# A change to a kernel

A Trainium2 kernel in Tile. Each change is traced through the code before it is run; then its result is given, and at the end why.

## The inputs

From the reference program:

~~~python
D_MODEL = 1024
BATCH = 1
SEQ = 512
DEPTH = 2
GRID_W = 64
CTX_LEN = 256
N_EVEN = (DEPTH + 1) // 2
N_ODD = DEPTH // 2
HEAD_DIM = 64
BLK = 128
A_HEADS = 4
A_DIM = 128
A_WIDTH = A_HEADS * A_DIM
A_CHUNK = 64
B_HEADS = 8
B_KV = 2
B_WIN = 128
C_HEADS = 8
C_KV = 2
D_HEADS = 8
NA_ROWS = 8
NA_COLS = 16
MIX_WIDTH = A_WIDTH + B_HEADS * HEAD_DIM
D_FF = 2816
ROPE_THETA = 10000.0
EPS = 1e-6
NEG = -1e30
EVEN_SPLITS = (A_WIDTH, A_WIDTH, A_WIDTH, A_WIDTH, 4 * A_HEADS, B_HEADS * HEAD_DIM, B_KV * HEAD_DIM, B_KV * HEAD_DIM)
ODD_SPLITS = (C_HEADS * HEAD_DIM, C_KV * HEAD_DIM, C_KV * HEAD_DIM, D_HEADS * HEAD_DIM, D_HEADS * HEAD_DIM, D_HEADS * HEAD_DIM)
EVEN_COLS = sum(EVEN_SPLITS)
ODD_COLS = sum(ODD_SPLITS)
kernel_name = 'hybrid_mlstm_swa_gqa_natten_prefix'
f32 = jnp.float32
_drawn_inputs = setup_inputs
def setup_inputs(seed: int = 0) -> dict:
    key = jax.random.key(seed)
    ks = jax.random.split(key, 24)
    nrm = lambda k, shape, s: jax.random.normal(k, shape, f32) * s
    D = D_MODEL
    gk = jax.random.split(ks[13], 4)
    mlstm_gate_b = jnp.concatenate([
        nrm(gk[0], (N_EVEN, A_HEADS), 0.1),
        3.0 + 3.0 * jax.random.uniform(gk[1], (N_EVEN, A_HEADS), f32),
        nrm(gk[2], (N_EVEN, A_HEADS), 0.1),
        3.0 + 3.0 * jax.random.uniform(gk[3], (N_EVEN, A_HEADS), f32)], axis=-1)
    return {
        'x': nrm(ks[0], (BATCH, SEQ, D), 1.0),
        'c': nrm(ks[1], (BATCH, D), 1.0),
        'ctx': nrm(ks[2], (BATCH, CTX_LEN, D), 1.0),
        'c_ctx': nrm(ks[3], (D,), 1.0),
        'ada_w': nrm(ks[4], (DEPTH, D, 6 * D), 0.3 * D ** -0.5),
        'ada_b': nrm(ks[5], (DEPTH, 6 * D), 0.02),
        'norm_g': 1.0 + nrm(ks[6], (DEPTH, 2, D), 0.02),
        'w_out': nrm(ks[7], (DEPTH, MIX_WIDTH, D), MIX_WIDTH ** -0.5),
        'ffn_up': nrm(ks[8], (DEPTH, D, 2 * D_FF), D ** -0.5),
        'ffn_conv_w': nrm(ks[9], (DEPTH, 3, 2 * D_FF), 3 ** -0.5),
        'ffn_conv_b': nrm(ks[10], (DEPTH, 2 * D_FF), 0.02),
        'ffn_down': nrm(ks[11], (DEPTH, D_FF, D), D_FF ** -0.5),
        'even_w_in': nrm(ks[12], (N_EVEN, D, EVEN_COLS), D ** -0.5),
        'mlstm_gate_b': mlstm_gate_b,
        'mlstm_head_g': 1.0 + nrm(ks[14], (N_EVEN, A_WIDTH), 0.02),
        'swa_qk_g': 1.0 + nrm(ks[15], (N_EVEN, 2, HEAD_DIM), 0.02),
        'swa_sink': nrm(ks[16], (N_EVEN, B_HEADS), 0.5),
        'odd_w_in': nrm(ks[17], (N_ODD, D, ODD_COLS), D ** -0.5),
        'gqa_qk_g': 1.0 + nrm(ks[18], (N_ODD, 2, HEAD_DIM), 0.02),
        'na_qk_g': 1.0 + nrm(ks[19], (N_ODD, 2, HEAD_DIM), 0.02),
        'na_rpb': nrm(ks[20], (N_ODD, D_HEADS, 2 * NA_ROWS - 1, 2 * NA_COLS - 1), 0.5),
    }
def setup_inputs(seed=0):
    import zlib
    import numpy as np
    out = dict(_drawn_inputs(seed))
    spreads = {}
    factors = {'norm_g': 8.0,
     'ffn_conv_b': 8.0,
     'mlstm_head_g': 8.0,
     'swa_qk_g': 8.0,
     'swa_sink': 8.0,
     'gqa_qk_g': 8.0,
     'na_qk_g': 8.0,
     'na_rpb': 8.0}
    for name, (base, spread) in spreads.items():
        noise = np.random.default_rng([zlib.crc32(name.encode()), seed]).standard_normal(out[name].shape)
        drawn = base * np.exp(spread * noise) if base else spread * noise
        out[name] = jnp.asarray(drawn.astype(out[name].dtype))
    for name, factor in factors.items():
        out[name] = (out[name] * factor).astype(out[name].dtype)
    return out
~~~

## The kernel

This version passes the check below. Parts that the changes do not touch are left out, as marked.

~~~python
from contextlib import ExitStack
import concourse.bass as bass
import concourse.tile as tile
from concourse import mybir
F32 = mybir.dt.float32
F32R = mybir.dt.float32r
I32 = mybir.dt.int32
AF = mybir.ActivationFunctionType
ALU = mybir.AluOpType
AX = mybir.AxisListType
PSUM = bass.MemoryType.PSUM
DRAM = bass.MemoryType.DRAM
P = 128
KT = 8
LAT = 512
CTX = 256
TOK = LAT + CTX
NLT = LAT // P
NTT = TOK // P
DFF_T = 22
NEG = -1e30
EPS = 1e-6
GROUPS = ((0, 8), (8, 15), (15, 22))
# ... lines 24 to 26 left out
BF = (2, 1, 1, 1, 3, 2)
PACE1, PACE, WP = 2.2, 2.5, 0.55
AHEAD = 2
PVUP = 300
MP = ((1, 2), (1, 3), (1, 4), (1, 5))
ORDER = mybir.DependencyInfo(mybir.DependencyClass.NoSync, mybir.DependencyReason.DATA)
AFTER = mybir.DependencyInfo(mybir.DependencyClass.Sync, mybir.DependencyReason.DATA)
class Net:
    def __init__(self, tc, ctx, d, out, dbg=None):
# ... lines 36 to 38 left out
        self.cst = en(tc.tile_pool(name="cst", bufs=1))
        self.res = en(tc.tile_pool(name="res", bufs=1))
        self.stg = en(tc.tile_pool(name="stg", bufs=1))
        self.dram = en(tc.tile_pool(name="dram", bufs=1, space=DRAM))
        self.ps = en(tc.tile_pool(name="ps", bufs=1, space=PSUM))
# ... lines 44 to 50 left out
    def n(self, s):
        self.uid += 1
        return f"{s}_{self.uid}"
    def pool(self, name, es, bufs=1, side=None):
        return es.enter_context(self.tc.tile_pool(name=name, bufs=bufs, reuse_waits="tile", side=side))
    def psum(self, tag, cols=512):
        bufs = {"s": 2, "t": 2, "mm": 1, "o": 1}[tag]
        return self.ps.tile([P, 1024 if tag == "s" else 512], F32, tag=tag, bufs=bufs, name=self.n(tag))
    def mmps(self):
        self.mmi += 1
        return self.psum(self.mmtags[self.mmi % len(self.mmtags)])
    def show(self, name, ap):
        if self.dbg and name in self.dbg:
            self.nc.sync.dma_start(self.dbg[name], ap)
    def load(self, name, shape, src):
        t = self.cst.tile(shape, F32, name=name)
        self.nc.sync.dma_start(t, src)
        return t
    def constants0(self):
        nc, d, cst = self.nc, self.d, self.cst
        self.cT = self.load("cT", [P, KT, 2], d["cT"])
        self.adab = self.load("adab", [P, 2, 48], d["adab"])
        self.normg = self.load("normg", [P, 4, KT], d["normg"])
        self.ident = cst.tile([P, P], F32, name="ident")
        nc.gpsimd.memset(self.ident, 1.0)
        nc.gpsimd.affine_select(self.ident, self.ident, pattern=[[1, P]], base=0, channel_multiplier=-1,
                                compare_op=ALU.is_equal, fill=0.0)
        self.pick = cst.tile([P, 2, 2], F32, name="pick")
        v = self.ident.rearrange("p (a q x) -> p a q x", a=2, q=2)[:, :, :, 0:2]
        nc.vector.tensor_tensor(self.pick, v[:, 0], v[:, 1], op=ALU.add)
        self.ones = cst.tile([P, 1], F32, name="ones")
        nc.gpsimd.memset(self.ones, 1.0)
        self.sc = cst.tile([P, KT, 32], F32, name="sc")
        nc.vector.memset(self.sc, 0.0)
        nc.scalar.activation(self.sc[:, :, 0:2], self.cT, AF.Silu)
        self.mod = [cst.tile([P, 48, 2], F32, name=f"mod{l}") for l in range(2)]
        self.avec = [[cst.tile([P, KT, 2], F32, name=f"avec{l}{i}") for i in range(2)] for l in range(2)]
    def constants(self):
        nc, d, load = self.nc, self.d, self.load
        self.headg = load("headg", [P, 4], d["headg"])
        self.gateb = load("gateb", [P, 16], d["gateb"].to_broadcast([P, 16]))
        self.sink = load("sink", [P, 8], d["sink"].to_broadcast([P, 8]))
        self.qkg = load("qkg", [P, 3, 2, 64], d["qkg"].to_broadcast([P, 384]).rearrange("p (a b c) -> p a b c", a=3, b=2))
        self.convw = load("convw", [P, 2, 3, 44], d["convw"])
        self.convb = load("convb", [P, 2, 44], d["convb"])
        self.cos = load("cos", [P, NLT, 64], d["cos"])
        self.sin = load("sin", [P, NLT, 64], d["sin"])
    def rsqrt(self, pool, ss, n, scale):
        nc = self.nc
        ms = pool.tile([P, n], F32, tag="rs_ms", bufs=2, name=self.n("ms"))
        y = pool.tile([P, n], F32, tag="rs_y", bufs=2, name=self.n("y"))
        t = pool.tile([P, n], F32, tag="rs_t", bufs=2, name=self.n("rt"))
        nc.vector.tensor_scalar(ms, ss, scale, EPS, op0=ALU.mult, op1=ALU.add)
        yi = y.bitcast(I32)
        nc.vector.tensor_scalar(yi, ms.bitcast(I32), 1, None, op0=ALU.logical_shift_right)
        nc.vector.tensor_scalar(yi, yi, -1.0, float(0x5F3759DF), op0=ALU.mult, op1=ALU.add)
        for _ in range(3):
            nc.vector.tensor_tensor(t, y, y, op=ALU.mult)
            nc.vector.scalar_tensor_tensor(t, t, -0.5, ms, op0=ALU.mult, op1=ALU.mult)
            nc.vector.scalar_tensor_tensor(y, t, 1.5, y, op0=ALU.add, op1=ALU.mult)
        return y
    def raw(self):
        return self.stg.tile([P, 1024], F32, tag="raw", bufs=WR, name=self.n("raw"))
    def wchunk(self, src, cols, keep=None):
        nc = self.nc
        raw = self.raw()
        new = keep or (lambda tag: self.stg.tile([P, 1024], F32R, tag=tag, bufs=WH, name=self.n(tag)))
        hi, lo = new("whi"), new("wlo")
        self.lead = nc.sync.dma_start(raw[:, :cols], src).ins.name
        nc.scalar.activation(hi[:, :cols], raw[:, :cols], AF.Copy)
        nc.gpsimd.tensor_tensor(lo[:, :cols], raw[:, :cols], hi[:, :cols], op=ALU.subtract)
        self.due = self.due + self.pace if self.work else 0.0
        while self.work and self.due >= 1.0:
            self.due -= 1.0
            self.step()
        return hi, lo
    def step(self):
        try:
            next(self.work[0])
        except StopIteration:
            self.work.pop(0)
    def flush(self):
        while self.work:
            self.step()
    def mm3(self, W, streams):
        nc = self.nc
        nk = len(W)
        for k, (wh, wl) in enumerate(W):
            for ps, hh, hl in streams:
                nc.tensor.matmul(ps, wh, hh(k), start=(k == 0), stop=False, skip_group_check=True)
            for ps, hh, hl in streams:
                nc.tensor.matmul(ps, wh, hl(k), start=False, stop=False, skip_group_check=True)
            for ps, hh, hl in streams:
                nc.tensor.matmul(ps, wl, hh(k), start=False, stop=(k == nk - 1), skip_group_check=True)
    def ada_round(self, l, r, pool, tag="o"):
        nc, d = self.nc, self.d
        acc = self.psum(tag)
        for k in range(KT):
            for h in range(2):
                raw = self.raw()
                dma = nc.sync.dma_start(raw, d["ada"][l, r, k, h])
                self.tc.add_manual_dep(dma.ins, self.lead, ORDER)
                for q in (2 * h, 2 * h + 1):
# ... lines 154 to 157 left out
        sb = pool.tile([P, 512], F32, tag="ada", bufs=1, name=self.n("adasb"))
        nc.vector.tensor_copy(sb, acc)
        tp = self.psum("t")
        for i in range(4):
            nc.tensor.transpose(tp[:, i * P:(i + 1) * P], sb[:, i * P:(i + 1) * P], self.ident)
        nc.vector.tensor_tensor(
            self.mod[l][:, r * 16:(r + 1) * 16, :].rearrange("p (q i) s -> p q i s", q=4),
            tp.rearrange("p (i q x) -> p q i x", q=4, x=32)[:, :, :, 0:2],
            self.adab[:, l, r * 16:(r + 1) * 16].rearrange("p (q i) -> p q i", q=4).unsqueeze(3).to_broadcast([P, 4, 4, 2]),
            op=ALU.add)
# ... lines 168 to 173 left out
    def ada_load(self, j, pool):
        raws = []
        for g in range(2):
            raw = pool.tile([P, 1024], F32, tag="raw0", bufs=RB0, name=self.n("raw")) if g else self.raw()
            self.nc.sync.dma_start(raw, self.d["ada0"][j, g].rearrange("p k c -> p (k c)"))
            raws.append(raw)
        return raws
    def ada_first(self, j, raws, pool):
        nc = self.nc
        acc = self.psum("t")
        for k in range(KT):
            for q in range(2):
                r = 64 * (k % 2) + 32 * q
                nc.tensor.matmul(acc[r:r + 32, :P], self.sc[:, k, :], raws[k // 4][:, (k % 4) * 256 + q * P:(k % 4) * 256 + q * P + P],
                                 start=(k < 2), stop=(k >= KT - 2), skip_group_check=True)
        sb = pool.tile([P, P], F32, tag="ada0", bufs=2, name=self.n("ada0"))
        nc.vector.tensor_copy(sb, acc[:, :P])
        tp = self.psum("t")
        nc.tensor.matmul(tp[:, 0:4], sb, self.pick.rearrange("p q s -> p (q s)"), start=True, stop=True)
        nc.vector.tensor_tensor(self.mod[0][:, 0:16, :].rearrange("p (a j) s -> p a j s", a=2)[:, :, j, :],
                                tp[:, 0:4].rearrange("p (q s) -> p q s", s=2),
                                self.adab[:, 0, 0:16].rearrange("p (a j) -> p a j", a=2)[:, :, j].unsqueeze(2).to_broadcast([P, 2, 2]),
                                op=ALU.add)
        nc.vector.tensor_scalar(self.avec[0][0][:, j, :], self.mod[0][:, 8 + j, :], 1.0, self.normg[:, 0, j:j + 1],
                                op0=ALU.add, op1=ALU.mult)
    def modcol(self, l, part, j, s):
        return self.mod[l][:, part * 8 + j, s:s + 1]
    def sq_acc(self, pool, acc, x, first, pool_add=False):
        nc = self.nc
        if first:
            nc.scalar.activation(acc, x, AF.Square)
        else:
            n = x.shape[-1]
            sq = pool.tile([P, 512], F32, tag="sq", bufs=self.nb[0], name=self.n("sq"))
            nc.scalar.activation(sq[:, :n], x, AF.Square)
            (nc.gpsimd if pool_add else nc.vector).tensor_tensor(acc, acc, sq[:, :n], op=ALU.add)
    def norm_stat(self, pool, *accs, tags=("t", "t")):
        nc = self.nc
        tp = self.psum(tags[0])
        at, nt = [], 0
        for acc, n in accs:
            at.append(nt)
            for t in range(n // P):
                nc.tensor.matmul(tp[:, nt:nt + 1], acc[:, t * P:(t + 1) * P], self.ones, start=True, stop=True)
                nt += 1
        y = self.rsqrt(pool, tp[:, :nt], nt, 1.0 / 1024)
        rbs = []
        for (acc, n), t0 in zip(accs, at):
            bp = self.psum(tags[1])
            for t in range(n // P):
                nc.tensor.matmul(bp[:, t * P:(t + 1) * P], y[:, t0 + t:t0 + t + 1].to_broadcast([P, P]), self.ident, start=True, stop=True)
            rb = pool.tile([P, 512], F32, tag="rb", bufs=2, name=self.n("rb"))
            nc.scalar.activation(rb[:, :n], bp[:, :n], AF.Copy)
            rbs.append(rb)
        return rbs
    def norm_tile(self, pool, l, i, j, X, rb, t0, n, s, hh, hl, o0):
        nc = self.nc
        tm = pool.tile([P, 512], F32, tag="ntmp", bufs=self.nb[1], name=self.n("ntmp"))
        a, b, c = tm[:, :n], X[:, j, t0:t0 + n], rb[:, :n]
        if (l, i, n) == (1, 0, LAT):
            a, b, c = a.rearrange("p (c r) -> p r c", r=8), b.rearrange("p (r c) -> p r c", r=8), c.rearrange("p (r c) -> p r c", r=8)
        nc.vector.scalar_tensor_tensor(a, b, self.avec[l][i][:, j, s:s + 1], c, op0=ALU.mult, op1=ALU.mult)
        sh = self.modcol(l, 3 * i, j, s)
        nc.scalar.activation(hh[:, j, o0:o0 + n], tm[:, :n], AF.Identity, bias=sh)
        nc.vector.scalar_tensor_tensor(hl[:, j, o0:o0 + n], tm[:, :n], sh, hh[:, j, o0:o0 + n], op0=ALU.add, op1=ALU.subtract)
    def norm_apply(self, pool, l, i, X, acc, t0, n, s, hh, hl, o0):
        rb, = self.norm_stat(pool, (acc, n))
        for j in range(KT):
            self.norm_tile(pool, l, i, j, X, rb, t0, n, s, hh, hl, o0)
    def htiles(self):
        r = self.res
        return (r.tile([P, KT, LAT], F32R, tag="hlh", name=self.n("hlh")), r.tile([P, KT, LAT], F32R, tag="hll", name=self.n("hll")),
                r.tile([P, KT, CTX], F32R, tag="hch", name=self.n("hch")), r.tile([P, KT, CTX], F32R, tag="hcl", name=self.n("hcl")))
    def chunks(self, blk, ncols, ksplit, keep=None):
        W = []
        for (k0, k1) in ksplit:
            hi, lo = self.wchunk(blk[:, k0:k1, :].rearrange("p k c -> p (k c)"), (k1 - k0) * ncols, keep)
            for k in range(k1 - k0):
                W.append((hi[:, k * ncols:(k + 1) * ncols], lo[:, k * ncols:(k + 1) * ncols]))
        return W
    def gemm_set(self, W, ncols, ts, H, evac):
        nc = self.nc
        for k in range(KT):
            for t, ps in ts:
                hh, hl, o = (H[0], H[1], t * P) if t < NLT else (H[2], H[3], (t - NLT) * P)
                a, b = hh[:, k, o:o + P], hl[:, k, o:o + P]
                nc.tensor.matmul(ps[:, :ncols], a, W[k][0], start=(k == 0), stop=False, skip_group_check=True)
                nc.tensor.matmul(ps[:, :ncols], a, W[k][1], start=False, stop=False, skip_group_check=True)
                nc.tensor.matmul(ps[:, :ncols], b, W[k][0], start=False, stop=(k == KT - 1), skip_group_check=True)
        for t, ps in ts:
            evac(t, ps[:, :ncols])
    def gemm_tok(self, blk, ncols, ksplit, tiles, H, evac):
        W = self.chunks(blk, ncols, ksplit)
        for t in tiles:
            self.gemm_set(W, ncols, [(t, self.mmps())], H, evac)
    def wide(self):
        s2 = [self.psum("s") for _ in range(2)]
        return [(t, s2[t // 2][:, t % 2 * 512:t % 2 * 512 + 512]) for t in range(NLT)]
    K2 = ((0, 4), (4, 8))
    def gate_rows(self, GI, GF, pool, cols):
        nc = self.nc
        NC = NTT
        def row(nm, zero=False):
            t = pool.tile([64, TOK], F32, name=self.n(nm))
            if zero:
                nc.gpsimd.memset(t, 0.0)
            return t
# ... lines 281 to 293 left out
        nc.vector.scalar_tensor_tensor(az, zs, -1.0, zs, op0=ALU.mult, op1=ALU.max)
        nc.scalar.activation(az, az, AF.Exp, scale=-1.0)
        nc.scalar.activation(az, az, AF.Ln, bias=1.0)
        nc.vector.scalar_tensor_tensor(zs, zs, 0.0, az, op0=ALU.min, op1=ALU.subtract)
        F, B = slice(0, 4), slice(32, 36)
# ... lines 299 to 304 left out
        def small(nm):
            t = pool.tile([64, NC], F32, name=self.n(nm))
            nc.vector.memset(t, 0.0)
            return t
# ... lines 309 to 325 left out
        M = cm
        dM = self.dram.tile([64, TOK], F32, name="dM")
        nc.sync.dma_start(dM, M)
        dD = self.dram.tile([1, 64 * NC], F32, name="dD")
        nc.sync.dma_start(dD.rearrange("o (p c) -> (o p) c", c=NC), dec)
        dbc = cols["pool"].tile([P, 64 * NC], F32, name="dbc")
# ... lines 332 to 334 left out
        nc.vector.tensor_tensor(az, b, M, op=ALU.add)
        nc.scalar.activation(az, az, AF.Exp, scale=-1.0)
        nc.vector.tensor_tensor(ch(kp), ch(a), bc(ml), op=ALU.subtract)
        nc.scalar.activation(kp, kp, AF.Exp)
        col = cols["pool"].tile([P, 4, NC, 2, 4], F32, name="gcols")
        for i, q in enumerate((a, zs, az, kp)):
            tp = self.psum("t")
            for c in range(NC):
                nc.tensor.transpose(tp[:, c * 64:(c + 1) * 64], q[:, c * P:(c + 1) * P], self.ident[:64, :64])
            nc.vector.tensor_copy(col[:, i], tp[:, :64 * NC].rearrange("p (c d x) -> p c d x", d=2, x=32)[:, :, :, 0:4])
        cols.update(col=col, dbc=dbc, dM=dM)
    def mlstm_head(self, h, qT, kT, V, hs, ss, pool, cols):
# ... lines 347 to 349 left out
        for d in range(2):
            r = 32 * d + h
            m = pool.tile([P, NTT, P], F32, tag="Mb", bufs=BF[0], name=self.n("Mb"))
# ... lines 353 to 357 left out
        kt = pool.tile([P, NTT, P], F32, tag="kt", bufs=BF[1], name=self.n("kt"))
        for g0, g1 in ((0, 4), (4, 6)):
            tp = self.psum("t")
            for c in range(g0, g1):
                nc.tensor.transpose(tp[:, (c - g0) * P:(c - g0 + 1) * P], kT[:, h, c * P:(c + 1) * P], self.ident)
            nc.scalar.activation(kt[:, g0:g1, :].rearrange("p c x -> p (c x)"), tp[:, :(g1 - g0) * P], AF.Copy)
        C = pool.tile([P, 2, NTT, 129], F32, tag="C", bufs=BF[2], name=self.n("C"))
        for d, order in ((0, (4, 5, 0, 1, 2, 3)), (1, (5, 4, 3, 2, 1, 0))):
            kw = pool.tile([P, NTT, P], F32, tag="kw", bufs=BF[3], name=self.n("kw"))
            nc.gpsimd.tensor_tensor(kw, kt, col[:, 3, :, d, h].unsqueeze(2).to_broadcast([P, NTT, P]), op=ALU.mult)
            for i, c in enumerate(order[:-1]):
                U = self.psum("t")
# ... lines 370 to 376 left out
        for c in (4, 5, 0, 1, 2, 3):
# ... lines 378 to 380 left out
            W = pool.tile([P, 2, P], F32, tag="W", bufs=BF[4], name=self.n("W"))
            for d in range(2):
                nc.scalar.activation(W[:, d], Mb[d][:, c], AF.Exp, scale=-1.0, bias=col[:, 0, c, d, h:h + 1])
            nc.vector.tensor_tensor(W, W, St[:, :P].unsqueeze(1).to_broadcast([P, 2, P]), op=ALU.mult)
            ps = self.psum("s").rearrange("p (d x) -> p d x", d=2)
            num = pool.tile([P, 2, 129], F32, tag="num", bufs=BF[5], name=self.n("num"))
            for d in range(2):
                inter = c != (4, 5)[d]
                nc.tensor.matmul(ps[:, d, 0:129], W[:, d], V[:, c, h, :], start=True, stop=True)
                if inter:
                    nc.tensor.matmul(ps[:, d, 129:258], qT[:, h, sl], C[:, d, c, :], start=True, stop=True)
                    nc.scalar.activation(num[:, d], ps[:, d, 129:258], AF.Identity, scale=col[:, 1, c, d, h:h + 1])
                    nc.vector.tensor_tensor(num[:, d], num[:, d], ps[:, d, 0:129], op=ALU.add)
                else:
                    nc.vector.tensor_copy(num[:, d], ps[:, d, 0:129])
            dn = pool.tile([P, 2], F32, tag="dn", bufs=2, name=self.n("dn"))
# ... lines 397 to 400 left out
            nc.vector.scalar_tensor_tensor(hs[:, c, h, :], num[:, 1, :P], dn[:, 1:2], num[:, 0, :P], op0=ALU.mult, op1=ALU.add)
            nc.scalar.activation(num[:, 0, :P], hs[:, c, h, :], AF.Square, accum_out=ss[:, c, h:h + 1])
    def rope_tables(self, pool, which, i, sq=0.125):
        nc = self.nc
# ... lines 405 to 417 left out
    def g_scaled(self, pool, which, i, sq=0.125):
        g = pool.tile([P, 64], F32, name=self.n("gq"))
        self.nc.vector.tensor_scalar(g, self.qkg[:, which, i, :], sq if i == 0 else 1.0, None, op0=ALU.mult)
        return g
    def qk_norm(self, pool, X, nt, nh, g, rope, tmp=None):
# ... lines 423 to 426 left out
        ss = pool.tile([P, nt * nh], F32, tag="qss", bufs=2, name=self.n("qss"))
        for t in range(nt):
            sq = tmp(pool)
            nc.scalar.activation(sq[:, :w], X[:, t, :], AF.Square)
            nc.vector.tensor_reduce(ss[:, t * nh:(t + 1) * nh], hv(sq[:, :w]), axis=AX.X, op=ALU.add)
        y = self.rsqrt(pool, ss, nt * nh, 1.0 / 64)
        for t in range(nt):
            x = hv(X[:, t, :])
            nc.vector.tensor_tensor(x, x, y[:, t * nh:(t + 1) * nh].unsqueeze(2).to_broadcast([P, nh, 64]), op=ALU.mult)
            if rope is None and g is None:
                continue
            if rope is None or t >= NLT:
                nc.gpsimd.tensor_tensor(x, x, g.unsqueeze(1).to_broadcast([P, nh, 64]), op=ALU.mult)
            else:
                gc, gs = rope
                rt = tmp(pool)
                rv = rt[:, :w].rearrange("p (h b f e) -> p h b f e", b=2, f=2, e=16)
                xv = X[:, t, :].rearrange("p (h b f e) -> p h b f e", b=2, f=2, e=16)
                gv = gs[:, t, :].rearrange("p (b f e) -> p b f e", b=2, f=2)
# ... lines 446 to 449 left out
                nc.vector.tensor_tensor(x, x, gc[:, t, :].unsqueeze(1).to_broadcast([P, nh, 64]), op=ALU.mult)
                nc.vector.tensor_tensor(X[:, t, :], X[:, t, :], rt[:, :w], op=ALU.add)
    def move(self, out, in_):
        self.moved = self.nc.sync.dma_start(out.bitcast(F32), in_.bitcast(F32)).ins.name
    def stacks(self, pool, X, c0, nt, tag, swapped, bufs=2, rev=False, g=None):
        nc = self.nc
        n = nt * P
        new = lambda: pool.tile([P, n], F32R, tag=tag, bufs=bufs, name=self.n(tag))
        T = [new(), new()]
        L = [new(), new()] if swapped else [pool.tile([P, TOK], F32R, tag="stL", bufs=1, name=self.n("stL"))[:, :n]] * 2
        for g0 in range(0, nt, 4):
            g1 = min(nt, g0 + 4)
            tp = self.psum("t")
            for t in range(g0, g1):
                nc.tensor.transpose(tp[:, (t - g0) * P:(t - g0 + 1) * P], X[:, t, c0:c0 + P], self.ident)
            src = tp[:, :(g1 - g0) * P]
            if rev:
                src = src[:, ::-1]
            c = lambda t: t[:, n - g1 * P:n - g0 * P] if rev else t[:, g0 * P:g1 * P]
            if g is not None:
                nc.scalar.activation(c(T[0]), src, AF.Copy, scale=g)
            else:
                nc.scalar.activation(c(T[0]), src, AF.Copy)
            if g is None:
                nc.vector.tensor_tensor(c(L[0]), src, c(T[0]), op=ALU.subtract)
            else:
                nc.vector.scalar_tensor_tensor(c(L[0]), src, g, c(T[0]), op0=ALU.mult, op1=ALU.subtract)
        A, B = slice(0, 64), slice(64, 128)
# ... lines 478 to 485 left out
    def probs(self, pool, Pt, src, mx, n, m=None, sign=1.0):
        nc = self.nc
        m = m or n
        sm = pool.tile([P, 1], F32, tag="sm", bufs=6, name=self.n("sm"))
        nc.scalar.activation(Pt[:, :m], src, AF.Exp, bias=mx, scale=sign, accum_out=sm)
        nc.vector.reciprocal(sm, sm)
        nc.gpsimd.tensor_scalar(Pt[:, :n], Pt[:, :n], sm, 0.0, op0=ALU.mult, op1=ALU.add)
    def ptile(self, pool):
        return pool.tile([P, self.maxn + self.padn], F32, tag="P", bufs=self.pbufs, name=self.n("P"))
    def turn(self, pool, Pts, nb):
# ... lines 496 to 498 left out
        for e in range(2):
            PT = pool.tile([P, self.maxn // P, P], F32, tag="PT", bufs=PTB, name=self.n("PT"))
            for g0 in range(0, nb, step):
                tp = self.psum("t")
                g1 = min(nb, g0 + step)
                for b in range(g0, g1):
                    nc.tensor.transpose(tp[:, (b - g0) * P:(b - g0 + 1) * P], Pts[e][:, b * P:(b + 1) * P], self.ident)
                dst = PT[:, g0:g1, :].rearrange("p b x -> p (b x)")
                if g0 == 0 and e < self.pve:
                    c = nc.vector.tensor_copy(dst, tp[:, :(g1 - g0) * P])
                else:
                    c = nc.scalar.activation(dst, tp[:, :(g1 - g0) * P], AF.Copy)
                copies.append(c.ins.name)
            PTs.append(PT)
        return PTs, copies
    def pvs(self, jobs):
        nc = self.nc
        first = True
        with self.tc.high_priority(offset=PVUP):
            for (PTs, _), keys, vcol, o in jobs:
                nb = len(keys)
                for b, kt in enumerate(keys):
                    for e in range(2):
                        m = nc.tensor.matmul(o[64 * e:64 * e + 64, :], vcol(kt, e), PTs[e][:, b, :],
                                             start=(b == 0), stop=(b == nb - 1), skip_group_check=True)
                        if first:
                            for (_, copies), *_ in jobs:
                                for c in copies:
                                    self.tc.add_manual_dep(m.ins, c, AFTER)
                            first = False
    def mix_out(self, ps, n, hi, lo):
        self.nc.scalar.activation(hi, ps[:, :n], AF.Copy)
        self.nc.vector.tensor_tensor(lo, ps[:, :n], hi, op=ALU.subtract)
    def start(self, X, H, pool, ev_gate, room):
        nc, d = self.nc, self.d
        self.constants0()
        raws, W = {}, []
        for k0 in range(0, KT, 2):
            nc.sync.dma_start(X[:, k0:k0 + 2, :LAT], d["xT"][:, k0:k0 + 2, :])
        raws[0] = self.ada_load(0, pool)
        for k0 in range(0, KT, 4):
            nc.sync.dma_start(X[:, k0:k0 + 4, LAT:], d["ctxT"][:, k0:k0 + 4, :])
        for (k0, k1) in ((0, 3), (3, 6), (6, 8)):
            hi, lo = self.wchunk(d["wg"][:, k0:k1, :].rearrange("p k c -> p (k c)"), (k1 - k0) * 272)
            W += [(hi[:, k * 272:(k + 1) * 272], lo[:, k * 272:(k + 1) * 272]) for k in range(k1 - k0)]
        def ada(j):
            if j < KT:
                self.ada_first(j, raws[j] if j in raws else self.ada_load(j, pool), pool)
        sums = [[room[:, 2 * i + h].rearrange("p a b -> p (a b)")[:, :n] for h in range(2)] for i, n in enumerate((LAT, CTX))]
        rbs = []
        for i, (a, b) in enumerate(((0, LAT), (LAT, TOK))):
            got = set()
            for j in range(KT):
                h = int(i == 0 and j in (1, 3))
                self.sq_acc(pool, sums[i][h], X[:, j, a:b], h not in got, h)
                got.add(h)
            if len(got) > 1:
                nc.vector.tensor_tensor(sums[i][0], sums[i][0], sums[i][1], op=ALU.add)
            rbs += self.norm_stat(pool, (sums[i][0], b - a), tags=(("t", "t"), ("mm", "o"))[i])
        for j in range(AHEAD):
            ada(j)
        s2 = [self.psum("s") for _ in range(2)]
        banks = [b[:, o:o + 272] for b in s2 for o in (0, 512)] + [self.psum("mm")[:, :272], self.psum("o")[:, :272]]
        for j in range(KT):
            ada(j + AHEAD)
            for (t0, n, s) in ((0, LAT, 0), (LAT, CTX, 1)):
                self.norm_tile(pool, 0, 0, j, X, rbs[s], t0, n, s, H[2 * s], H[2 * s + 1], 0)
            for t in range(NTT):
                hh, hl, o = (H[0], H[1], t * P) if t < NLT else (H[2], H[3], (t - NLT) * P)
                a, b = hh[:, j, o:o + P], hl[:, j, o:o + P]
                nc.tensor.matmul(banks[t], a, W[j][0], start=(j == 0), stop=False, skip_group_check=True)
                nc.tensor.matmul(banks[t], a, W[j][1], start=False, stop=False, skip_group_check=True)
                nc.tensor.matmul(banks[t], b, W[j][0], start=False, stop=(j == KT - 1), skip_group_check=True)
        self.constants()
        for t in range(NTT):
            ev_gate(t, banks[t])
    def even_mixer(self, es):
        nc, d = self.nc, self.d
        outer = self.pool("l0", es)
        kv = outer.tile([P, NTT, 256], F32, name="kv")
        bq = outer.tile([P, NTT, 512], F32, name="bq")
        hs = outer.tile([P, NTT, 4, P], F32, name="hs")
        ss = outer.tile([P, NTT, 4], F32, name="ss")
        ms = ExitStack()
        mp = self.pool("ml", ms)
        cols = {"pool": mp}
        rs = ExitStack()
        rp = self.pool("rows", rs)
        GI = rp.tile([P, NTT, 64], F32, name="GI")
        GF = rp.tile([P, NTT, 64], F32, name="GF")
        nc.gpsimd.memset(GI, 0.0)
        nc.gpsimd.memset(GF, 0.0)
        def ev_gate(t, ps):
            nc.scalar.activation(kv[:, t, :], ps[:, 16:272], AF.Copy)
            pv = ps[:, 0:16].rearrange("p (d g h) -> p d g h", d=2, g=2)
            gb = self.gateb.rearrange("p (d g h) -> p d g h", d=2, g=2)
            for g, G in enumerate((GI, GF)):
                nc.vector.tensor_tensor(G[:, t, :].rearrange("p (d x) -> p d x", d=2)[:, :, 0:4], pv[:, :, g, :], gb[:, :, g, :],
                                        op=ALU.add)
        X = self.res.tile([P, KT, TOK], F32, tag="xt", name="x0")
        H = self.htiles()
# ... lines 600 to 605 left out
        qk = self.res.tile([P, 2, 4, TOK], F32, tag="xt", name="qk")
        hp = self.pool("mlh", ms)
        V = hp.tile([P, NTT, 4, 129], F32, name="V")
        nc.gpsimd.memset(V[:, :, :, 128], 1.0)
# ... lines 610 to 612 left out
        def fm(i, h):
            hi, lo = self.wchunk(d["wqk"][4 * i + h].rearrange("p k c -> p (k c)"), 1024)
            W = [(hi[:, k * P:(k + 1) * P], lo[:, k * P:(k + 1) * P]) for k in range(KT)]
            sc = 1.0 if i == 0 else float(P) ** -0.5
            if h < 2:
                pl = self.psum("s")
                self.mm3(W, [(pl[:, :LAT], lambda k: H[0][:, k], lambda k: H[1][:, k]),
                             (pl[:, LAT:TOK], lambda k: H[2][:, k], lambda k: H[3][:, k])])
                nc.scalar.activation(qk[:, i, h, :], pl[:, :TOK], AF.Copy, scale=sc)
            else:
                for s, t0, n in ((0, 0, LAT), (1, LAT, CTX)):
                    pl = self.mmps()
                    self.mm3(W, [(pl[:, :n], lambda k: H[2 * s][:, k], lambda k: H[2 * s + 1][:, k])])
                    nc.scalar.activation(qk[:, i, h, t0:t0 + n], pl[:, :n], AF.Copy, scale=sc)
        def ev_v(b):
            return lambda t, ps: nc.vector.tensor_copy(V[:, t, 2 * b:2 * b + 2, 0:P], ps.rearrange("p (h e) -> p h e", h=2))
        def ev_bq(b):
            return lambda t, ps: nc.vector.tensor_copy(bq[:, t, b * 256:(b + 1) * 256], ps)
        tiles = range(NTT)
        for pr in range(2):
# ... lines 633 to 639 left out
            for h in (2 * pr, 2 * pr + 1):
                self.mlstm_head(h, qk[:, 0], qk[:, 1], V, hs, ss, hp, cols)
        self.mmtags = ["o"]
        self.work = [self.ada_round(0, 2, outer, "mm")]
# ... lines 644 to 649 left out
        self.qk_norm(hp, bq, NTT, 8, gq, self.rope_tables(hp, 0, 0, -0.125))
        ms.close()
        y = self.rsqrt(outer, ss.rearrange("p t h -> p (t h)"), NTT * 4, 1.0 / P)
        y2 = outer.tile([P, NTT * 4], F32, name="y2")
        nc.vector.tensor_scalar(y2, y, 0.5, None, op0=ALU.mult)
        def ev_ao(b):
            def f(t, ps):
                th = outer.tile([P, 256], F32, tag="th", bufs=2, name=self.n("th"))
                nc.scalar.activation(th, ps, AF.Tanh, scale=0.5)
                hv = hs[:, t, 2 * b:2 * b + 2, :].rearrange("p h e -> p (h e)")
                nc.vector.scalar_tensor_tensor(hv, th, 1.0, hv, op0=ALU.add, op1=ALU.mult)
                for h in (2 * b, 2 * b + 1):
                    nc.vector.tensor_scalar(hs[:, t, h, :], hs[:, t, h, :], y2[:, 4 * t + h:4 * t + h + 1], None, op0=ALU.mult)
            return f
        ap = self.pool("at0", es)
        self.pbufs = PB0
        mask = ap.tile([P, 7, P], F32, name="mask")
# ... lines 667 to 671 left out
        nsink = ap.tile([P, 8], F32, name="nsink")
# ... lines 673 to 675 left out
        def mixed(h):
            tp = self.psum("s")
            for t in range(NTT):
                nc.tensor.transpose(tp[:, t * P:(t + 1) * P], hs[:, t, h, :], self.ident)
            g = self.headg[:, h:h + 1]
            for i, (c0, c1) in enumerate(((0, LAT), (LAT, TOK))):
                nc.scalar.activation(M[2 * i][:, h, :], tp[:, c0:c1], AF.Identity, scale=g)
                nc.vector.scalar_tensor_tensor(M[2 * i + 1][:, h, :], tp[:, c0:c1], g, M[2 * i][:, h, :], op0=ALU.mult, op1=ALU.subtract)
        def pair(p, qs):
            kT, kS = ks[p // 2]
# ... lines 686 to 688 left out
            for i in range(NTT):
# ... lines 690 to 701 left out
                for e in range(2):
# ... lines 703 to 711 left out
                    mx = ap.tile([P, 1], F32, tag="mx", bufs=6, name=self.n("mx"))
                    Pt = self.ptile(ap)
                    nc.gpsimd.tensor_copy(Pt[:, n:n + 1], nsink[:, h:h + 1])
                    nc.vector.tensor_tensor_reduce(out=Pt[:, :n], in0=s[:, at:at + n],
                                                   in1=mask.rearrange("p b x -> p (b x)")[:, m0 * P:m0 * P + n],
                                                   scale=1.0, scalar=nsink[:, h:h + 1], op0=ALU.add, op1=ALU.min, accum_out=mx)
                    self.probs(ap, Pt, Pt[:, :n + 1], mx, n, n + 1, -1.0)
                    Pts.append(Pt)
# ... lines 720 to 732 left out
        Q, M = [prep(0)], []
        moved = self.moved
        first = pair(0, Q[0])
# ... lines 736 to 741 left out
        for _ in first:
# ... lines 743 to 746 left out
        X = self.res.tile([P, KT, TOK], F32, tag="xt", name="x1")
        for k0 in range(KT):
            for o, src in ((X[:, k0:k0 + 1, :LAT], d["xT"]), (X[:, k0:k0 + 1, LAT:], d["ctxT"])):
                dma = nc.sync.dma_start(o, src[:, k0:k0 + 1, :])
                self.tc.add_manual_dep(dma.ins, moved, ORDER)
# ... lines 752 to 755 left out
    def odd_mixer(self, H, xd, es):
        nc, d = self.nc, self.d
        outer = self.pool("l1", es, side="right")
        W = d["wodd"]
        cq = outer.tile([P, NLT, 512], F32, tag="cq", name="cq")
        oC = cq.rearrange("p t (a x) -> p a t x", x=P)
        big = self.res.tile([P, 6144], F32, tag="xt", name="l1xt")
# ... lines 763 to 765 left out
        def ev(dst, b, eng):
            def f(t, ps):
                o = dst[:, t, b * 256:(b + 1) * 256]
                if eng:
                    nc.vector.tensor_copy(o, ps)
                else:
                    nc.scalar.activation(o, ps, AF.Copy)
            return f
        def scores(q, ks, s):
            for j, (a, b) in enumerate(zip(q, ks)):
                nc.tensor.matmul(s[:, 0:512], a, b[:, 0:512], start=(j == 0), stop=(j == 1), skip_group_check=True)
                nc.tensor.matmul(s[:, 512:768], a, b[:, 512:768], start=(j == 0), stop=(j == 1), skip_group_check=True)
# ... lines 778 to 780 left out
        tmp = lambda pool: pool.tile([P, 256], F32, tag="nt", bufs=2, name=self.n("nt"))
        ckv = ap.tile([P, NTT, 256], F32, tag="ckv", name="ckv")
# ... lines 783 to 786 left out
        nag = ap.tile([P, 2], F32, name="nag")
# ... lines 788 to 791 left out
        wk = outer.tile([P, 2, 1024], F32R, tag="nq", name="wk")
# ... lines 793 to 800 left out
        nq = outer.tile([P, NLT, 512], F32, tag="nq", name="nq")
# ... lines 802 to 811 left out
        for p in range(4):
# ... lines 813 to 819 left out
            for i in range(NLT):
                Pts = []
                for e in range(2):
# ... lines 823 to 825 left out
                    mx = ap.tile([P, 1], F32, tag="mx", bufs=6, name=self.n("mx"))
# ... lines 827 to 841 left out
        def prepD(p):
# ... lines 843 to 845 left out
            E = (self.res.tile([P, 8, 256], F32, tag=("hch", "hcl")[p // 2], name=self.n("E")) if p % 2 else
                 ap.tile([P, 7, 256], F32, tag="E", bufs=1, name=self.n("E")))
            nc.gpsimd.memset(E[:, 3], 0.0)
            for e in range(2):
                h = 2 * p + e
                R = raw[:, e * 512:e * 512 + 265]
# ... lines 852 to 861 left out
        mid = ap.tile([P, 3, 512], F32, tag="ckv", name="mid")
        nc.sync.dma_start(mid[0:64], nv[64:128, 0:3, :])
        nc.sync.dma_start(mid[64:128], nv[0:64, 1:4, :])
        M = self.htiles()[:2]
# ... lines 866 to 870 left out
        for p in range(4):
            ks, qs, E = nxt
            def vcol(kt, e):
                c = slice(p * P + 64 * e, p * P + 64 * e + 64)
                return nv[:, kt, c] if kt < NTT else mid[:, kt - NTT, c]
# ... lines 876 to 879 left out
            for y in range(NLT):
# ... lines 881 to 884 left out
                for e in range(2):
                    s = self.psum("s")
                    K = ks[e][0]
# ... lines 888 to 890 left out
                    mx = ap.tile([P, 1], F32, tag="mx", bufs=6, name=self.n("mx"))
                    S = self.ptile(ap)
                    nc.vector.tensor_tensor_reduce(out=two(S), in0=two(s), in1=E[:, 4 + v:2:-1 - v, :] if e else E[:, v:4:3 - v, :],
                                                   scale=1.0, scalar=3.0e38, op0=ALU.add, op1=ALU.min, accum_out=mx)
                    self.probs(ap, S, S[:, 0:512], mx, 512, sign=-1.0)
                    Pts.append(S)
# ... lines 897 to 904 left out
        Xp = [outer.tile([P, 4, LAT], F32, tag=t, name="x" + t) for t in ("cq", "nq")]
# ... lines 906 to 910 left out
        X = self.res.tile([P, KT, TOK], F32, tag="xt", name="x2")
        return X, part, M
    def out_proj(self, l, ksel, xin, xout, streams, accs):
        nc, d = self.nc, self.d
        for jp in range(4):
            W = {0: [], 1: []}
# ... lines 917 to 923 left out
            for jj in range(2):
                j = 2 * jp + jj
                for i, (hh, hl, o0, n, t0, s) in enumerate(streams):
# ... lines 927 to 929 left out
                    nc.vector.scalar_tensor_tensor(xs, ps[:, :n], self.modcol(l, 2, j, s), xin(j)[:, t0:t0 + n], op0=ALU.mult, op1=ALU.add)
                    if accs is not None:
                        self.sq_acc(self.nrm, accs[i], xs, j == 0)
    def ffn(self, l, X, H, T, tail, es, fin=None, work=None):
# ... lines 934 to 937 left out
        def banks(j, half):
            if lat_only:
                u = self.psum("s" if j != 1 else ("mm", "o")[half])[:, :LAT]
                return [u[:, a:b] for a, b in segs] + [u]
            u = self.psum("s")
            return [u[:, a:b] for a, b in segs] + [u[:, :T]]
        def weights(j, half, spare=False):
            w = d["up"][l, j + half * DFF_T].rearrange("p k c -> p (k c)")
            n = 512 if spare else 1024
            W = []
            for c in range(0, 1024, n):
                keep = (lambda tag: gp.tile([P, T], F32R, tag=f"g{tag[1]}{6 + c // n}", bufs=1, name=self.n(tag))[:, :n]) if spare else None
                hi, lo = self.wchunk(w[:, c:c + n], n, keep)
                W += [(hi[:, k * P:(k + 1) * P], lo[:, k * P:(k + 1) * P]) for k in range(n // P)]
            return W
        def stream(us, i):
            a, b = segs[i]
            if lat_only and i == 0:
                return us[i], lambda k: H[2][:, k], lambda k: H[3][:, k]
            if lat_only or i == 0:
                return us[i], lambda k: H[0][:, k, a:b], lambda k: H[1][:, k, a:b]
            return us[i], lambda k: H[2][:, k], lambda k: H[3][:, k]
        def conv(j, half, us):
            f = j + half * DFF_T
            y = gp.tile([P, T], F32, tag=f"cv{half}", bufs=2, name=self.n("cv"))
            w = lambda i: self.convw[:, l, i, f:f + 1]
            if len(us) > 2:
                nc.scalar.activation(y, us[2], AF.Identity, scale=w(1), bias=self.convb[:, l, f:f + 1])
            else:
                for u, (a, b) in zip(us, segs):
                    nc.scalar.activation(y[:, a:b], u, AF.Identity, scale=w(1), bias=self.convb[:, l, f:f + 1])
            for u, (a, b) in [(us[2], (0, LAT))] if lat_only else zip(us, segs):
                n = b - a
# ... lines 971 to 975 left out
        for gi, (p0, p1) in enumerate(GROUPS):
            G = []
# ... lines 978 to 992 left out
            for j in range(p0, p1):
                cv = []
                for half in range(2):
                    u = ready.get((j, half))
                    if u is None:
                        W = weights(j, half)
# ... lines 999 to 1004 left out
                gh = gp.tile([P, T], F32R, tag=f"gh{j - p0}", bufs=1, name=self.n("gh"))
                gl = gp.tile([P, T], F32R, tag=f"gl{j - p0}", bufs=1, name=self.n("gl"))
# ... lines 1007 to 1015 left out
            for streams in passes:
                for j in range(KT):
                    nk = p1 - p0
                    hi, lo = self.wchunk(d["down"][l, j, :, p0:p1, :].rearrange("p k c -> p (k c)"), nk * P)
                    W = [(hi[:, k * P:(k + 1) * P], lo[:, k * P:(k + 1) * P]) for k in range(nk)]
# ... lines 1021 to 1023 left out
                    for o0, n, t0, s, acc in cut:
# ... lines 1025 to 1027 left out
                        nc.vector.scalar_tensor_tensor(xs, ps[:, :n], self.modcol(l, 5, j, s), xs, op0=ALU.mult, op1=ALU.add)
                        if acc is not None:
                            self.sq_acc(self.nrm, acc, xs, j == 0)
                        if fin and last:
                            fin(j, t0, n, xs)
                if last and streams[0][4] is not None:
                    yield streams[0]
    def acc(self, n):
        return self.nrm.tile([P, 512], F32, tag="acc", bufs=2, name=self.n("acc"))[:, :n]
    def run(self):
# ... lines 1038 to 1049 left out
        H = self.htiles()
# ... lines 1051 to 1055 left out
        with ExitStack() as es:
            al, ac = self.acc(LAT), self.acc(CTX)
            H2 = None
            for o0, n, t0, s, a in self.ffn(0, X, H, TOK, [(0, LAT, 0, 0, al), (LAT, CTX, LAT, 1, ac)], es, work=(later, WP)):
                if H2 is None:
                    H2 = self.htiles()
                self.norm_apply(self.nrm, 1, 0, X, a, t0, n, s, H2[2 * s], H2[2 * s + 1], 0)
        ns.close()
        xd = self.dram.tile([P, KT, LAT], F32, name="xd")
# ... lines 1065 to 1074 left out
        H = self.htiles()
# ... lines 1076 to 1080 left out
        def fin(j, t0, n, xs):
            nc.sync.dma_start(self.out[j * P:(j + 1) * P, t0:t0 + n], xs)
# ... lines 1083 to 1087 left out
_SHAPES = {
    "cT": (P, KT, 2), "adab": (P, 2, 48), "normg": (P, 4, KT), "headg": (P, 4), "gateb": (1, 16), "sink": (1, 8),
    "qkg": (1, 384), "convw": (P, 2, 3, 44), "convb": (P, 2, 44), "cos": (P, NLT, 64), "sin": (P, NLT, 64),
    "cos1": (P, NLT, 64), "sin1": (P, NLT, 64), "cmask": (P, 3, 32), "nag": (P, 2), "rpb": (8 * 465 + 128,), "xT": (P, KT, LAT), "ctxT": (P, KT, CTX),
    "ada": (2, 3, KT, 2, P, 1024), "ada0": (KT, 2, P, 4, 256), "wg": (P, KT, 272), "wqk": (8, P, KT, P), "wtok": (6, P, KT, 256),
    "wodd": (9, P, KT, 256), "wout": (2, 2, 4, P, 4, 256), "up": (2, 44, P, KT, P), "down": (2, 8, P, 22, P),
}
def layout(inputs):
    import numpy as np
    g = {k: np.asarray(v) for k, v in inputs.items()}
    C = np.ascontiguousarray
    D = 1024
# ... lines 1100 to 1103 left out
    a["adab"] = C(g["ada_b"].reshape(2, 48, P).transpose(2, 0, 1))
    a["ada"] = C(g["ada_w"].reshape(2, KT, P, 3, 2, 1024).transpose(0, 3, 1, 4, 2, 5))
    a["ada0"] = C(g["ada_w"][0][:, 0:2048].reshape(2, 4, P, 2, KT, P).transpose(4, 0, 2, 1, 3, 5)).reshape(KT, 2, P, 4, 256)
    a["normg"] = C(g["norm_g"].reshape(4, KT, P).transpose(2, 0, 1))
# ... lines 1108 to 1130 left out
    sgn = np.tile(np.concatenate([-np.ones(16), np.ones(16)]), 2).astype(f)
# ... lines 1132 to 1145 left out
def build(nc, dbg_shapes=None):
    d = {k: nc.dram_tensor(k, s, F32, kind="ExternalInput").ap() for k, s in _SHAPES.items()}
    out = nc.dram_tensor("out", (1024, LAT), F32, kind="ExternalOutput").ap()
    dbg = {k: nc.dram_tensor("dbg_" + k, s, dt, kind="ExternalOutput").ap() for k, (s, dt) in (dbg_shapes or {}).items()}
    with tile.TileContext(nc, schedule_with_timeline_sim=True) as tc:
        with ExitStack() as ctx:
            Net(tc, ctx, d, out, dbg).run()
def kernel(**inputs):
    import numpy as np
    import concourse.bacc as bacc
    from concourse.bass_utils import run_bass_kernel_spmd
    nc = bacc.Bacc("TRN2", target_bir_lowering=False, num_devices=1)
    build(nc)
    r = run_bass_kernel_spmd(nc, [layout(inputs)], core_ids=[0])
    return np.ascontiguousarray(np.asarray(r.results[0]["out"]).T)[None]
~~~

## The check

Each version is built for the chip and then run in the instruction-level simulator with its race detector on. The run must end, and the outputs must be finite and agree with the reference within bounds. A version can fail by a data race, a semaphore race, a deadlock, NaN or inf, wrong values, a read of memory that it has not written, or a refusal by the build. The simulator fills memory that was never written with NaN and refuses most reads of bytes that still belong to an earlier tile. Tile gives a tile its slot at its first write; tiles of one tag take their slots in the order in which the code first writes them, while other ready work may be reordered; a deadlock over slots is found when the kernel is built. The race detector takes semaphore waits and drains, with what follows from them, as order. Queue order serves between TensorE's matmuls and transposes, except in the row-tile case below; on another engine it does not order a compute instruction's write after an earlier compute instruction's read, whatever the distance. It also counts as data races, when nothing orders them, two engines on one PSUM bank and 32-partition quadrant, reads included; two matmuls from different row tiles of one tiling mode into one bank and quadrant; and two Pool instructions in which different Q7 cores both read or both write the same 16 partitions, the cores being counted from each operand's start partition. A wait on an engine's compute instruction covers its earlier compute instructions. Most reads of SBUF or PSUM bytes last written under another tensor's name are refused, padding included.

## Change 1, to the kernel above

~~~diff
--- before.py
+++ after.py
@@ -95,20 +95,24 @@
         self.convb = load("convb", [P, 2, 44], d["convb"])
         self.cos = load("cos", [P, NLT, 64], d["cos"])
         self.sin = load("sin", [P, NLT, 64], d["sin"])
-    def rsqrt(self, pool, ss, n, scale):
-        nc = self.nc
-        ms = pool.tile([P, n], F32, tag="rs_ms", bufs=2, name=self.n("ms"))
-        y = pool.tile([P, n], F32, tag="rs_y", bufs=2, name=self.n("y"))
-        t = pool.tile([P, n], F32, tag="rs_t", bufs=2, name=self.n("rt"))
+    def rsqrt(self, pool, ss, n, scale, room=None):
+        nc = self.nc
+        out = pool.tile([P, n], F32, tag="rs_y", bufs=2, name=self.n("y"))
+        if room is None:
+            ms = pool.tile([P, n], F32, tag="rs_ms", bufs=2, name=self.n("ms"))
+            t = pool.tile([P, n], F32, tag="rs_t", bufs=2, name=self.n("rt"))
+            y = out
+        else:
+            ms, t, y = (room[:, i * n:(i + 1) * n] for i in range(3))
         nc.vector.tensor_scalar(ms, ss, scale, EPS, op0=ALU.mult, op1=ALU.add)
         yi = y.bitcast(I32)
         nc.vector.tensor_scalar(yi, ms.bitcast(I32), 1, None, op0=ALU.logical_shift_right)
         nc.vector.tensor_scalar(yi, yi, -1.0, float(0x5F3759DF), op0=ALU.mult, op1=ALU.add)
-        for _ in range(3):
+        for i in range(3):
             nc.vector.tensor_tensor(t, y, y, op=ALU.mult)
             nc.vector.scalar_tensor_tensor(t, t, -0.5, ms, op0=ALU.mult, op1=ALU.mult)
-            nc.vector.scalar_tensor_tensor(y, t, 1.5, y, op0=ALU.add, op1=ALU.mult)
-        return y
+            nc.vector.scalar_tensor_tensor(out if i == 2 else y, t, 1.5, y, op0=ALU.add, op1=ALU.mult)
+        return out
     def raw(self):
         return self.stg.tile([P, 1024], F32, tag="raw", bufs=WR, name=self.n("raw"))
     def wchunk(self, src, cols, keep=None):
@@ -216,7 +220,7 @@
             for t in range(n // P):
                 nc.tensor.matmul(tp[:, nt:nt + 1], acc[:, t * P:(t + 1) * P], self.ones, start=True, stop=True)
                 nt += 1
-        y = self.rsqrt(pool, tp[:, :nt], nt, 1.0 / 1024)
+        y = self.rsqrt(pool, tp[:, :nt], nt, 1.0 / 1024, tp[:, 64:])
         rbs = []
         for (acc, n), t0 in zip(accs, at):
             bp = self.psum(tags[1])
@@ -544,6 +548,8 @@
         def ada(j):
             if j < KT:
                 self.ada_first(j, raws[j] if j in raws else self.ada_load(j, pool), pool)
+        for j in range(AHEAD):
+            ada(j)
         sums = [[room[:, 2 * i + h].rearrange("p a b -> p (a b)")[:, :n] for h in range(2)] for i, n in enumerate((LAT, CTX))]
         rbs = []
         for i, (a, b) in enumerate(((0, LAT), (LAT, TOK))):
@@ -555,8 +561,6 @@
             if len(got) > 1:
                 nc.vector.tensor_tensor(sums[i][0], sums[i][0], sums[i][1], op=ALU.add)
             rbs += self.norm_stat(pool, (sums[i][0], b - a), tags=(("t", "t"), ("mm", "o"))[i])
-        for j in range(AHEAD):
-            ada(j)
         s2 = [self.psum("s") for _ in range(2)]
         banks = [b[:, o:o + 272] for b in s2 for o in (0, 512)] + [self.psum("mm")[:, :272], self.psum("o")[:, :272]]
         for j in range(KT):
~~~

### Trace

1. The diff in order.
- `rsqrt` signature: new `room=None`. `out` takes tag `rs_y` (bufs 2), and `rs_ms`/`rs_t` are allocated only without `room`. With it, `ms, t, y` are three n-column slices of `room`.
- Newton loop: the index is named, and the third trip writes `out` instead of `y`. The function returns `out`.
- `norm_stat`: passes `tp[:, 64:]`, columns 64..511 of the PSUM tile `tp`, as `room`.
- `start`: the two `ada(j)` calls (AHEAD = 2) move from after the two `norm_stat` calls to before `sums`. They touch tags `t`, `raw`, `raw0` and `ada0`, plus `mod[0]` and `avec[0][0]`.

2. Do callers without `room` still get the old computation? `qk_norm` and the mLSTM finish call `self.rsqrt(pool, ss, nt * nh, 1.0 / 64)` and `self.rsqrt(outer, ..., NTT * 4, 1.0 / P)`. There `y = out`, so trip i = 2 writes `out`, which is `y`. The arithmetic is unchanged. The first-write order is also unchanged: `ms` at the first `tensor_scalar`, `y` at the shift, `t` in the loop. The order of the `tile()` calls does not matter, since a slot comes at the first write.

3. Sizes with `room`. In `start`, i = 0: n = LAT = 512, so nt = 4 and `tp[:, :4]` holds the sums. `ms` = columns 64..67, `t` = 68..71, `y` = 72..75. For i = 1: tag `mm`, nt = 2, `ms` = 64..65, `t` = 66..67, `y` = 68..69. The `psum` tiles for `t` and `mm` have 512 columns, so 448 remain from column 64. Nothing leaves the bank, and column 0..3 input is disjoint from the room.

4. Who writes the room before it is read? `tensor_scalar(ms, ss, ...)` writes all n columns of `ms`. `tensor_scalar(yi, ms.bitcast(I32), 1, ...)` writes all of `y`. `tensor_tensor(t, y, y, ...)` writes all of `t` before its first use as input. Each is written under the name of `tp` itself, so no unwritten or foreign bytes are met.

5. Are the PSUM writes legal by dtype? F32 and I32 are both 4 bytes, and the slices start at multiples of 4 bytes, so the write rule is met. These are all VectorE instructions, which can read and write PSUM. The first two `tensor_scalar` lines have one tensor input each, and the third works on `yi` alone. Those three stand.

6. How many PSUM tensor inputs does each loop line take? Trip 0 for nt = 4:
- `nc.vector.tensor_tensor(t, y, y, op=ALU.mult)`: in0 = `tp[:, 72:76]`, in1 = `tp[:, 72:76]`, two PSUM tensor inputs.
- `nc.vector.scalar_tensor_tensor(t, t, -0.5, ms, ...)`: in0 = `tp[:, 68:72]`, in1 = `tp[:, 64:68]`, two again.
- `nc.vector.scalar_tensor_tensor(... , t, 1.5, y, ...)`: in0 = `tp[:, 68:72]`, in1 = `tp[:, 72:76]`, two again.
Trip 1 has the same operands. Trip 2 differs only in its output, `out` in SBUF. All nine instructions break the rule.

7. What does the rule say? The Trainium skill's page "PSUM — Partial Sum Buffer" states that a VectorE instruction may take at most one tensor input from PSUM. Given two, trn2 reads the second as zeros and reports no error. Pointer scalars are exempt, but `-0.5` and `1.5` are immediates, and `ms` and `y` are full stream inputs with nt columns. The `MATCH_VALUE_LOAD` pairs are the only other exemption, and these ops are not among them.

8. Could the passing lines show such a pair being accepted? `nc.vector.tensor_tensor(num[:, d], num[:, d], ps[:, d, 0:129], ...)` has `num` in SBUF. The `mod` addition pairs `tp` with `adab` in SBUF. `stacks` pairs `src` with `T[0]` in SBUF. `out_proj` pairs `ps` with `xin(j)`. The mask reduction pairs `s` with `mask`. The old Newton lines used SBUF tiles throughout. None pairs two PSUM tensors.

9. Consequence if the instruction is let through and behaves as the chip does. Trip 0: t = y * 0 = 0, then t = (0 * -0.5) * 0 = 0, up to sign, then y = (0 + 1.5) * 0 = 0. Trips 1 and 2 keep 0, and `out` = 0. `bp` becomes 0, `rb` = 0, and `norm_tile` yields only the shift. Values would be finite and far from the reference. If the builder checks the operand rule, the same first instruction is refused before any run.

10. Banks and engines around the room. The statistic matmuls write quadrants 0 to 3 of the bank of `tp`, and the VectorE chain reads their result, so a dependency orders it after them. The next `psum("t")` takes the other slot or waits for release. `bp` is a separate tile, and its matmul reads `y[:, ...]`, now `out` in SBUF, which TensorE requires. No bank conflict appears here.

11. Moved `ada` calls. `ada(0)` uses `raws[0]`, and `ada(1)` calls `ada_load(1, pool)`, taking one `raw` and one `raw0` slot. The three `wchunk` calls precede it both before and after the change, and `sq_acc` uses neither tag. RB0 and WR are left out, but the order of first writes within `raw` and `raw0` is unchanged.

12. Tag `t` after the move: each `ada_first` takes `acc` then `tp`, giving four allocations before the `norm_stat` pair. Each `acc` is freed by the copy to `sb`, and each `tp` by the addition and the avec line's inputs in SBUF. With two slots each later first write waits on an earlier reader that needs nothing later, so no cycle forms. `avec[0][0]` and `mod[0]` for j = 0, 1 are written earlier than before, ahead of `norm_tile`. `pick`, `adab`, `normg` and `sc` come from `constants0()`, which is called first.

13. Weighing. The reordering, extents, dtypes and written bytes close. The two-PSUM-input operands at `tensor_tensor(t, y, y)` do not, and they occur on every schedule in every `norm_stat`. An operand placement that the hardware rules forbid is met at build time, if the builder checks it, before any value exists. Without that check the zeros of step 9 give wrong values. The forecast is a refusal by the build, with wrong values as the second candidate.

Verdict before the run: the build refuses it (chance of passing: 15 in 100).

### Result

The version was refused by the build.

~~~text
AssertionError: tensor_tensor: in0 and in1 cannot both be in PSUM; an instruction reads at most one non-scalar input from PSUM (copy one to SBUF first)
  line 607, in even_mixer: self.start(X, H, self.nrm, ev_gate, hs)
  line 563, in start: rbs += self.norm_stat(pool, (sums[i][0], b - a), tags=(("t", "t"), ("mm", "o"))[i])
  line 223, in norm_stat: y = self.rsqrt(pool, tp[:, :nt], nt, 1.0 / 1024, tp[:, 64:])
  line 112, in rsqrt: nc.vector.tensor_tensor(t, y, y, op=ALU.mult)
~~~

## Trying a fix

Steps 6 and 7 found it: the message's `tensor_tensor`, line 112, takes `y` in PSUM as both inputs. A repair must leave at most one PSUM tensor input in each of the nine loop instructions; with only `y` in SBUF, `t` and `ms` would still meet, so the products are also reordered.

~~~diff
--- before.py
+++ after.py
@@ -102,7 +102,7 @@
             ms = pool.tile([P, n], F32, tag="rs_ms", bufs=2, name=self.n("ms"))
             t = pool.tile([P, n], F32, tag="rs_t", bufs=2, name=self.n("rt"))
-            y = out
         else:
-            ms, t, y = (room[:, i * n:(i + 1) * n] for i in range(3))
+            ms, t = (room[:, i * n:(i + 1) * n] for i in range(2))
+        y = out
         nc.vector.tensor_scalar(ms, ss, scale, EPS, op0=ALU.mult, op1=ALU.add)
         yi = y.bitcast(I32)
@@ -110,6 +110,6 @@
         nc.vector.tensor_scalar(yi, yi, -1.0, float(0x5F3759DF), op0=ALU.mult, op1=ALU.add)
         for i in range(3):
-            nc.vector.tensor_tensor(t, y, y, op=ALU.mult)
-            nc.vector.scalar_tensor_tensor(t, t, -0.5, ms, op0=ALU.mult, op1=ALU.mult)
+            nc.vector.scalar_tensor_tensor(t, ms, -0.5, y, op0=ALU.mult, op1=ALU.mult)
+            nc.vector.tensor_tensor(t, t, y, op=ALU.mult)
             nc.vector.scalar_tensor_tensor(out if i == 2 else y, t, 1.5, y, op0=ALU.add, op1=ALU.mult)
         return out
~~~

With `y = out` in SBUF, the inputs are `ms` with `y`, `t` with `y`, and `t` with `y`: one from PSUM each. The product is still -0.5 * ms * y * y, so only rounding changes, for every caller. `ms` and `t` keep their PSUM room and no SBUF tile is added. The remaining risks are the earlier `ada` calls and the longer life of `tp`; slot order shows no cycle, so a pass is likely. Chance of passing: 86 in 100.

The patched version passed the check.

The pass confirms that the loop builds with one PSUM input per instruction, that the reordered product stays within the bounds and that the earlier `ada` calls bring no race or deadlock; the patched version was not run on a chip. The patch cures the fault. It gives up the PSUM place of `y` and changes the rounding for callers without `room` too. No other printed place needs mending.

## Why change 1 failed

The deciding rule is at most one non-scalar PSUM input per VectorE instruction, the same operand named twice included. The Trainium skill's page "PSUM — Partial Sum Buffer" gives this limit. Before the change `ms`, `t` and `y` were all SBUF tiles, which protected the loop lines. `ss` was the only tensor in PSUM, and the first `tensor_scalar` read it alone.

On a chip. The build refuses this version, so no program exists and nothing reaches a chip.

The trace in hindsight. The forecast was right. Step 6 decided it by listing the operands of each loop line, and step 7 supplied the rule.

Step 9 left open whether the builder checks the rule, so the choice of a refusal over wrong values was a guess; the result settles it. The patched version keeps the moved `ada` calls and the PSUM room at column 64 for `ms` and `t`, so its pass supports steps 11 and 12, and steps 3 and 4 for those two. It does not test `y` in the room. The zeros of step 9 were not run.

To carry over. When temporaries of a VectorE routine move from SBUF into PSUM, list the tensor inputs of every instruction in it, the same tile used twice included and pointer scalars left out, and check that at most one lies in PSUM.
